# A change to a kernel

A Trainium2 kernel in Tile. Each change is traced through the code before it is run; then its result is given, and at the end why.

## The inputs

From the reference program:

~~~python
D_MODEL = 2048
BATCH = 1
SEQ = 256
DEPTH = 1
DEC_BATCH = 8
DEC_SEQ = 4
PAST_LEN = 2048
PAGE_SIZE = 128
A_WIDTH = D_MODEL // 2
N_HEADS_A = 4
DV_A = A_WIDTH // N_HEADS_A
DK_A = DV_A // 2
B_WIDTH = D_MODEL - A_WIDTH
DK_B = 128
N_HEADS_B = B_WIDTH // DK_B
DV_B = B_WIDTH // N_HEADS_B
D_FF = 5504
CONV_W = 3
CHUNK = 64
EPS = 1e-5
ALPHA = (2 * DEPTH) ** 0.25
BETA = (8 * DEPTH) ** -0.25
PROJ_SIZES = (N_HEADS_A * DK_A, N_HEADS_A * DK_A, A_WIDTH, N_HEADS_A, N_HEADS_A, A_WIDTH,
              N_HEADS_B * DK_B, N_HEADS_B * DK_B, B_WIDTH, B_WIDTH)
D_IN = sum(PROJ_SIZES)
kernel_name = 'hymba_mlstm_hgrn2_convffn_deepnorm_adaln_step'
_first_inputs = setup_inputs
_narrow_inputs = setup_inputs
~~~

The reference program's inputs, by name, type and shape:

~~~text
x_prompt: float32 [1, 256, 2048]
x_sample: float32 [8, 4, 2048]
state_mlstm_C: float32 [1, 8, 4, 128, 256]
state_mlstm_n: float32 [1, 8, 4, 128]
state_mlstm_m: float32 [1, 8, 4]
state_hgrn_S: float32 [1, 8, 8, 128, 128]
cache_ffn_conv: float32 [1, 8, 2, 5504]
c_prompt: float32 [1, 2048]
c_sample: float32 [8, 2048]
hgrn_lb_logits: float32 [2, 1024]
w_ada: float32 [1, 2048, 12288]
b_ada: float32 [1, 12288]
w_in: float32 [1, 2048, 7176]
b_gate_a: float32 [1, 2, 4]
norm_a: float32 [1, 1024]
norm_b: float32 [1, 1024]
w_out: float32 [1, 2048, 2048]
ln1_g: float32 [1, 2048]
ln1_b: float32 [1, 2048]
w_up: float32 [1, 2048, 11008]
conv_w: float32 [1, 3, 5504]
conv_b: float32 [1, 5504]
w_down: float32 [1, 5504, 2048]
ln2_g: float32 [1, 2048]
ln2_b: float32 [1, 2048]
~~~

## The kernel

This version passes the check below. Parts that the changes do not touch are left out, as marked.

~~~python
from contextlib import ExitStack
import numpy as np
import concourse.bacc as bacc
import concourse.bass as bass
import concourse.tile as tile
from concourse import mybir
from concourse.bass_utils import run_bass_kernel_spmd
F32 = mybir.dt.float32
F32R = mybir.dt.float32r
U8 = mybir.dt.uint8
AF = mybir.ActivationFunctionType
ALU = mybir.AluOpType
PSUM = bass.MemoryType.PSUM
P = 128
D = 2048
KT = 16
TP = 256
NB = 8
TS = 4
T = TP + NB * TS
SP0 = T - P
HA, HB = 4, 8
DVA = 256
DFF = 5504
NF = DFF // P
EPS = 1e-5
ALPHA = 2.0 ** 0.25
BIG = 3.0e38
GK = 8
NT = 72
NL = 3
NH = 4
NR = 4
NA = 3
WIDTH = 3
SPACING = 5
KG = (2, 2, 4, 4, 4)
NSPLIT = 28
NUP = 3
LEVELS = (1, 2, 4, 8, 16, 32, 64)
CHUNKS = (15, 14, 14)
PK = {}
_o = 0
for _n, _w in (("b_ada", 96), ("norm_a", 8), ("norm_b", 8), ("ln1_g", 16), ("ln1_b", 16), ("ln2_g", 16),
               ("ln2_b", 16), ("conv_w", 3 * NF), ("conv_b", NF), ("lb", 16)):
    PK[_n] = (_o, _o + _w)
    _o += _w
NPK = _o
CC = {}
_o = 0
for _n, _w in (("ident", P), ("i4", 32), ("ii4", 9), ("bm3", NB), ("cap", 416), ("dmask", T)):
    CC[_n] = (_o, _o + _w)
    _o += _w
NCC = _o
def _constants():
    c = np.zeros((P, NCC), np.float32)
    def put(name, a):
        c[: a.shape[0], CC[name][0]:CC[name][1]] = a
    p = np.arange(P)
    put("ident", np.eye(P, dtype=np.float32))
    t = np.arange(TP)
    tok = SP0 + p
    ts = TP + np.arange(NB * TS)
    same = (tok[:, None] >= TP) & ((tok[:, None] - TP) // TS == (ts[None, :] - TP) // TS)
# ... lines 65 to 69 left out
    put("i4", np.tile(np.eye(32, dtype=np.float32), (4, 1)))
    put("ii4", np.tile(np.eye(32, 9, dtype=np.float32), (4, 1)))
# ... lines 72 to 75 left out
    rows[:, 1] = np.where(first, -BIG, 0.0)
    lm = np.zeros((P, len(LEVELS), T // 2), np.float32)
    for i, m in enumerate(LEVELS):
        def pair(s, u):
            return (s // (2 * m) == u // (2 * m)) & (s % (2 * m) < m)
        r = p[p % (2 * m) >= m]
        lm[:, i, :P] = np.tile(pair(p[:, None], r[None, :]), (1, 2))
# ... lines 83 to 86 left out
WIN_ORDER = []
for _g in range(4):
    WIN_ORDER += [("a", _g), ("b", 2 * _g), ("b", 2 * _g + 1)]
Y_ORDER = [k for kind, h in WIN_ORDER for k in ((2 * h, 2 * h + 1) if kind == "a" else (8 + h,))]
O_QA, O_KA, O_VA, O_IA, O_FA, O_OA, O_FB, O_QB, O_VB, O_GB = (
    0, 512, 1024, 2048, 2052, 2056, 3080, 4104, 5128, 6152)
def head_cols(kind, h):
    if kind == "a":
        return [O_QA + h * P, O_KA + h * P, O_VA + h * DVA, O_VA + h * DVA + P, O_OA + h * DVA, O_OA + h * DVA + P]
    return [O_FB + h * P, O_QB + h * P, O_VB + h * P, O_GB + h * P]
class K:
    def __init__(self, ctx, tc, i, o):
        self.ctx, self.tc, self.nc, self.i, self.o = ctx, tc, tc.nc, i, o
        self.n = 0
    def nm(self, s):
        self.n += 1
        return f"{s}_{self.n}"
    def tt(self, out, a, b, op, eng=None):
        (eng or self.nc.vector).tensor_tensor(out=out, in0=a, in1=b, op=op)
    def stt(self, out, a, s, b, op0, op1):
        self.nc.vector.scalar_tensor_tensor(out=out, in0=a, scalar=s, in1=b, op0=op0, op1=op1)
    def tsc(self, out, a, s1, s2, op0, op1=None, eng=None):
        kw = {} if op1 is None else {"op1": op1}
        (eng or self.nc.vector).tensor_scalar(out=out, in0=a, scalar1=s1, scalar2=s2, op0=op0, **kw)
    def act(self, out, a, f, **kw):
        self.nc.scalar.activation(out, a, f, **kw)
    def mm(self, out, lhsT, rhs, start, stop, **kw):
        self.nc.tensor.matmul(out, lhsT, rhs, start=start, stop=stop, **kw)
    def ps(self, w, tag="sd"):
        return self.psum.tile([P, w], F32, tag=tag, name=self.nm(tag), bufs={"mm": 2, "ad": 1, "sd": 5}[tag])
    def t288(self, dt=F32):
        return self.misc.tile([P, T], dt, tag="t", name=self.nm("t"), bufs=NT)
    def pk(self, name, j, n=1):
        a = PK[name][0] + j
        return self.pks[:, a:a + n]
    def cst(self, name, rows=P):
        a, b = CC[name]
        return self.cs[:rows, a:b]
    def split(self, src, hi=None, lo=None):
        hi = self.t288(F32R) if hi is None else hi
        lo = self.t288(F32R) if lo is None else lo
        self.nc.scalar.copy(hi, src)
        self.tt(lo, src, hi.bitcast(F32), ALU.subtract)
        return hi, lo
    def queue_weights(self):
        i, q = self.i, []
        for g, ks in enumerate(KG):
            if g == len(KG) - 1:
                q.append(i["w_gate"])
            q += [i[f"w_in_a{g}"][p] for p in range(NSPLIT * ks // GK)]
# ... lines 137 to 139 left out
        q += [i["w_out_b"][z, p] for z in range(2) for p in range(KT // 2)]
        q += [i["w_up_a"][g, p] for g in range(4) for p in range(NUP)]
        j = 0
        for c, nk in enumerate(CHUNKS):
            for n in range(2 * max(j, NUP), 2 * (j + nk)):
                q += [i["w_up_b"][n - 2 * NUP][:, z * GK:(z + 1) * GK] for z in range(2)]
            j += nk
            for n in range(KT):
                q += [i[f"w_down{c}"][n][:, :GK], i[f"w_down{c}"][n][:, GK:]]
        self.wq = q
        self.w_raw, self.w_hi, self.w_lo, self.w_used = [], [], [], 0
    def load_to(self, n):
        while len(self.w_raw) < min(n, len(self.wq)):
            src = self.wq[len(self.w_raw)]
            raw = self.wp.tile([P, 1024], F32, tag="raw", name=self.nm("raw"), bufs=NR)
            w = int(np.prod(src.shape[1:]))
            self.nc.sync.dma_start(raw[:, :w], src.rearrange("p a c -> p (a c)") if len(src.shape) == 3
                                   else src.rearrange("p a b c -> p (a b c)"))
            self.w_raw.append((raw, w))
    def high_to(self, n):
        while len(self.w_hi) < min(n, len(self.wq)):
            self.load_to(len(self.w_hi) + 1)
            raw, w = self.w_raw[len(self.w_hi)]
            hi = self.wp.tile([P, 1024], F32R, tag="whi", name=self.nm("whi"), bufs=NH)
            self.nc.scalar.copy(hi[:, :w], raw[:, :w])
            self.w_hi.append(hi)
    def low_to(self, n):
        while len(self.w_lo) < min(n, len(self.wq)):
            self.high_to(len(self.w_lo) + 1)
            (raw, w), hi = self.w_raw[len(self.w_lo)], self.w_hi[len(self.w_lo)]
            lo = self.wp.tile([P, 1024], F32R, tag="wlo", name=self.nm("wlo"), bufs=NL)
            self.tt(lo[:, :w], raw[:, :w], hi[:, :w].bitcast(F32), ALU.subtract)
            self.w_lo.append(lo)
    def granule(self):
        n = self.w_used
        self.w_used += 1
        self.low_to(n + NL - 1)
        self.high_to(n + NH - 1)
        self.load_to(n + NL + NR - 1)
        return self.w_hi[n], self.w_lo[n]
    def products(self, ps, hl, c0, xs, first, last, w=P):
        hi, lo = hl
        for q, (xh, xl) in enumerate(xs):
            c = slice(c0 + q * w, c0 + (q + 1) * w)
            self.mm(ps, hi[:, c], xh, first and q == 0, False)
            self.mm(ps, hi[:, c], xl, False, False)
            self.mm(ps, lo[:, c], xh, False, last and q == len(xs) - 1)
    def project(self, xs):
        ps = self.ps(T, "mm")
        for k in range(0, len(xs), GK):
            part = xs[k:k + GK]
            self.products(ps, self.granule(), 0, part, k == 0, k + GK >= len(xs))
            self.slot()
        return ps
    def tick(self):
        for g in list(self.bg):
            if next(g, self) is self:
                self.bg.remove(g)
    def slot(self):
        self.tick()
        self.credit += self.rate
        while self.credit >= 1.0:
            self.credit -= 1.0
            self.ada_step()
        self.since += 1
        for g in list(self.active):
            if next(g, self) is self:
                self.active.remove(g)
    def later(self, *fs):
        def run():
            for f in fs:
                f()
                yield
        self.bg.append(run())
    def settle(self):
        while self.bg:
            self.tick()
    def ada_load(self, n):
        while len(self.ad_raw) < min(n, len(self.ad_order) * 4):
            s = len(self.ad_raw)
            raw = self.wp.tile([P, 4, 256], F32, tag="araw", name=self.nm("araw"), bufs=NA)
            blk, z = self.ad_order[s // 4]
            self.nc.sync.dma_start(raw, self.i["w_ada"][blk, z, s % 4])
            self.ad_raw.append(raw)
    def ada_step(self):
        s = self.ad_n
        if s >= 4 * len(self.ad_order):
            return
        self.ad_n += 1
        self.ada_load(s + NA)
        raw = self.ad_raw[s]
        g = s % 4
        if g == 0:
            if self.ad_pend is not None and self.ad_pend[0]:
                next(self.ad_pend[1])
            self.ad_ps = self.ps(256, "sd" if s // 4 % 2 and len(self.h) < KT else "ad")
        for q in range(4):
            self.mm(self.ad_ps[32 * q:32 * q + 32], self.csp[:, 4 * g + q, :], raw[:, q, :], g == 0, g == 3)
        if g == 3:
            self.ad_pend = [True, None]
            self.ad_pend[1] = self.ada_finish(*self.ad_order[s // 4], self.ad_ps, self.ad_pend)
            self.bg.append(self.ad_pend[1])
    def ada_finish(self, blk, z, ps, pend):
        sb = self.misc.tile([P, 256], F32, tag="adsb", name=self.nm("adsb"), bufs=2)
        self.nc.scalar.copy(sb, ps)
        pend[0] = False
        yield
        pt = self.ps(18)
        for q in range(2):
            self.mm(pt[:, 9 * q:9 * q + 9], sb[:, q * P:(q + 1) * P], self.cst("ii4"), True, True)
        yield
        j = 4 * blk + 2 * z
        m = self.mod[:, j:j + 2, :]
        self.tt(m, pt.rearrange("p (a b) -> p a b", b=9),
                self.pk("b_ada", j, 2).unsqueeze(2).to_broadcast([P, 2, 9]), ALU.add)
# ... lines 255 to 259 left out
    def mp(self, which, n):
        return self.mod[:, 16 * which + n, 0:1]
    def ms(self, which, n):
        return self.mod[:, 16 * which + n, 1:9].unsqueeze(2).to_broadcast([P, NB, TS])
    @staticmethod
    def smp(ap):
        return ap[:, TP:T].rearrange("p (b t) -> p b t", t=TS)
    def rstd_of(self, v, pool=False):
        r, q = self.t288(), self.t288()
        self.act(r, v, AF.Ln)
        self.act(r, r, AF.Exp, scale=-0.5)
        if pool:
            eng = self.nc.gpsimd
            self.tt(q, r, v, ALU.mult, eng=eng)
            self.tt(q, q, r, ALU.mult, eng=eng)
            self.tsc(q, q, -0.5, 1.5, ALU.mult, ALU.add, eng=eng)
            self.tt(r, r, q, ALU.mult, eng=eng)
            return r
        self.tt(q, r, v, ALU.mult)
        self.stt(q, q, -0.5, r, ALU.mult, ALU.mult)
        self.stt(r, q, 1.5, r, ALU.add, ALU.mult)
        return r
    def colsum(self, ps, t, k, n):
        j = 32 * (k % 4)
        self.mm(ps[j:j + 32], self.ones[:, :32], t, k < 4, k >= n - 4)
    def total(self, ps):
        sb = self.t288()
        self.nc.scalar.copy(sb, ps)
        out = self.ps(T)
        self.mm(out, self.ones, sb, True, True)
        return out
    def log1pexp(self, src):
        e = self.t288()
        self.act(e, src, AF.Abs)
        self.act(e, e, AF.Exp, scale=-1.0)
        self.act(e, e, AF.Ln, bias=1.0)
        return e
    def run(self):
        nc, tc, ctx, i = self.nc, self.tc, self.ctx, self.i
        self.misc = ctx.enter_context(tc.tile_pool(name="misc", bufs=1))
        self.wp = ctx.enter_context(tc.tile_pool(name="wp", bufs=1))
        self.psum = ctx.enter_context(tc.tile_pool(name="psum", bufs=1, space=PSUM))
        one = self.misc.tile
        self.cs = one([P, NCC], F32, name="cs")
        self.pks = one([P, NPK], F32, name="pks")
        self.mod = one([P, 96, 9], F32, name="mod")
        self.csp = one([P, KT, 32], F32, name="csp")
        self.lm = one([P, len(LEVELS), T // 2], U8, name="lm")
        self.ones = one([P, P], F32, name="ones")
        nc.gpsimd.memset(self.ones, 1.0)
        self.eps = one([P, 1], F32, name="eps")
        nc.gpsimd.memset(self.eps, EPS)
        nc.scalar.preload_act_table_set("natural_log_exp_and_others")
        self.queue_weights()
        self.active, self.bg, self.since, self.credit, self.rate = [], [], 99, 0.0, 0.0
        self.ad_order = [(b, z) for k in range(4) for z in range(2) for b in (k, 4 + k)]
        self.ad_order += [(b, z) for b in range(8, 24) for z in range(2)]
        self.ad_raw, self.ad_n, self.ad_pend, self.h = [], 0, None, []
        self.start()
        self.mixer()
        self.tail()
    def start(self):
        nc, i = self.nc, self.i
        ct = self.t288()[:, :KT * 9].rearrange("p (k c) -> p k c", c=9)
        nc.sync.dma_start(ct, i["ct"])
        xs = self.xs = [self.t288() for _ in range(KT)]
        for k in range(KT):
            nc.sync.dma_start(xs[k], i["xt"][:, k, :])
        self.ada_load(NA)
        a, b = CC["cap"][0], PK["b_ada"][1]
        nc.sync.dma_start(self.cs[:, :a], i["cst"][:, :a])
        nc.sync.dma_start(self.pks[:, :b], i["pk"][:, :b])
        nc.gpsimd.memset(self.csp, 0.0)
        e = self.t288()[:, :KT * 9].rearrange("p (k c) -> p k c", c=9)
        self.act(e, ct, AF.Abs)
        self.act(e, e, AF.Exp, scale=-1.0)
        self.act(e, e, AF.Ln, bias=1.0)
        self.stt(e, ct, 0.0, e, ALU.min, ALU.subtract)
        self.act(e, e, AF.Exp)
        self.tt(self.csp[:, :, 0:9], ct, e, ALU.mult)
        sm = self.ps(T)
        for k in range(KT):
            self.colsum(sm, xs[k], k, KT)
        mu = self.t288()
        self.tsc(mu, self.total(sm), 1.0 / (32 * D), None, ALU.mult)
        self.ada_step()
        self.ada_step()
        sq = self.ps(T)
        for k in range(KT):
            self.tt(xs[k], xs[k], mu, ALU.subtract, eng=nc.gpsimd if k % 3 == 2 else None)
            s = self.t288()
            if k % 4 == 3:
                self.tt(s, xs[k], xs[k], ALU.mult)
            else:
                self.act(s, xs[k], AF.Square)
            self.colsum(sq, s, k, KT)
            if k % 4 == 1:
                self.ada_step()
        var = self.t288()
        self.tsc(var, self.total(sq), 1.0 / (32 * D), EPS, ALU.mult, ALU.add)
# ... lines 360 to 363 left out
        for _ in range(2):
            self.tick()
            self.ada_step()
        k0, done = 0, 0
        for g, ks in enumerate(KG[:-1]):
            while len(self.h) < k0 + ks:
                self.tick()
            nj = GK // ks
            for p in range(NSPLIT // nj):
                hl = self.granule()
                for j in range(nj):
                    ps = self.ps(T, "sd" if j % 2 else "mm")
                    self.products(ps, hl, j * ks * P, self.h[k0:k0 + ks], True, True)
                    self.tick()
                    self.bg.append(self.partial(self.z[nj * p + j], ps, g == 0))
                for _ in range(2 if done < 13 or done % 3 == 0 else 1):
                    self.ada_step()
                done += 1
            k0 += ks
        while len(self.h) < KT:
            self.tick()
    def partial(self, a, ps, first):
        if first:
            self.nc.scalar.copy(a, ps)
        else:
            self.tt(a, a, ps, ALU.add)
        yield
    def hidden(self, k):
        x = self.xs[k]
        hf = self.t288()
        self.tt(x, x, self.rx, ALU.mult)
        self.tsc(hf[:, :TP], x[:, :TP], self.mp(1, k), self.mp(0, k), ALU.mult, ALU.add)
        self.tt(self.smp(hf), self.smp(x), self.ms(1, k), ALU.mult)
        self.tt(self.smp(hf), self.smp(hf), self.ms(0, k), ALU.add)
        yield
        self.h.append(self.split(hf))
    def mixer(self):
        nc, i = self.nc, self.i
        self.y = [None] * KT
        with self.tc.tile_pool(name="side", bufs=1) as side:
            self.side = side
            self.qm = []
            for j in range(2):
                t = side.tile([P, NB, 32], F32, name=f"qm{j}")
# ... lines 408 to 413 left out
            lmf = side.tile([P, len(LEVELS), T // 2], F32, tag="km", name="lmf", bufs=1)
# ... lines 415 to 418 left out
            ps = self.ps(T, "mm")
# ... lines 420 to 422 left out
            todo = []
            pend = [(kh, len(head_cols(*kh))) for kh in WIN_ORDER]
            have = []
            def ready(t):
                have.append(t)
                kh, n = pend[0]
                if len(have) == n:
                    todo.append((self.mlstm if kh[0] == "a" else self.hgrn, kh[1], list(have)))
                    have.clear()
                    pend.pop(0)
            def feed():
                if todo and g not in self.active and len(self.active) < WIDTH and self.since >= SPACING:
                    f, h, zs = todo.pop(0)
                    self.active.append(f(h, zs))
                    self.since = 0
            for p in range(NSPLIT // 2):
                hl = self.granule()
                for j in range(2):
                    ps = self.ps(T, "mm")
                    self.products(ps, hl, j * 512, self.h[12:], True, True)
                    self.tick()
                    self.later(lambda a=self.z[2 * p + j], ps=ps: (self.tt(a, a, ps, ALU.add), ready(a)))
                feed()
                self.slot()
            self.rate = 1.2
            slot = self.slot
            def fed():
                feed()
                slot()
            self.slot = fed
            for n in range(56 - NSPLIT):
                ps = self.project(self.h)
                a = self.t288()
                self.later(lambda a=a, ps=ps: (nc.scalar.copy(a, ps), ready(a)))
            self.r = []
            for n in range(KT):
# ... lines 459 to 462 left out
                nc.scalar.mul(x, x, ALPHA)
                self.later(lambda x=x, ps=ps, n=n: self.gated(x, ps, 2, n))
            self.bg.append(self.constants())
            for p in range(KT // 2):
                hl = self.granule()
                for j in range(2):
                    ps = self.ps(T, "mm")
                    self.products(ps, hl, j * 512, [self.y[k] for k in Y_ORDER[8:12]], True, True)
                    self.tick()
                    self.later(lambda n=2 * p + j, ps=ps: self.gated(self.r[n], ps, 2, n))
                self.slot()
            while todo or self.active:
                self.slot()
            self.settle()
            self.slot = slot
    def hgrn_lb(self):
        side = self.side
        self.lb = side.tile([P, HB], F32, name="lb")
        self.lb1 = side.tile([P, HB], F32, name="lb1")
        m = side.tile([P, HB], F32, name="lbm")
        e = side.tile([P, 2 * HB], F32, name="lbe")
        self.tt(m, self.pk("lb", 0, HB), self.pk("lb", HB, HB), ALU.max)
        for q in range(2):
            self.tt(e[:, q * HB:(q + 1) * HB], self.pk("lb", q * HB, HB), m, ALU.subtract)
# ... lines 487 to 491 left out
    def gates(self, ps):
        nc, i, side = self.nc, self.i, self.side
        H = HA
        row = lambda: self.t288()[:H]
        bg = side.tile([64, 1], F32, name="bg")
        nc.gpsimd.dma_start(bg, i["bg"])
        m0 = side.tile([H, NB], F32, name="m0")
# ... lines 499 to 502 left out
        rp = side.tile([P, T + 72], F32, name="rp")
        self.rp = rp
        nc.gpsimd.memset(rp, 0.0)
        self.em = side.tile([P, T], F32, name="em")
# ... lines 507 to 519 left out
        self.tt(L, L, e, ALU.subtract)
        self.stt(xf, xf, 0.0, L, ALU.min, ALU.subtract)
        b, g, gm, M = row(), row(), row(), row()
        nc.vector.tensor_tensor_scan(out=b, data0=rmul, data1=xf, initial=0.0, op0=ALU.mult, op1=ALU.add)
        yield
        self.tt(g, logi, b, ALU.subtract)
        nc.vector.tensor_copy(gm, g)
        self.tt(self.smp(gm)[:, :, 0], self.smp(g)[:, :, 0], m0, ALU.max)
        nc.vector.tensor_tensor_scan(out=M, data0=radd, data1=gm, initial=0.0, op0=ALU.add, op1=ALU.max)
        yield
        r4 = rp[:H]
        self.tsc(r4[:, :T], M, -1.0, None, ALU.mult)
        bc = lambda ap: ap.unsqueeze(2).to_broadcast([H, NB, TS])
        self.tt(r4[:, T:T + 32].rearrange("p (b t) -> p b t", t=TS), bc(m0), self.smp(M), ALU.subtract)
        self.tt(r4[:, T + 32:T + 40], m0, self.smp(M)[:, :, TS - 1], ALU.subtract)
# ... lines 535 to 543 left out
        mo = side.tile([H, 1 + NB], F32, name="mo")
# ... lines 545 to 555 left out
        self.gt = side.tile([P, 5, H], F32, name="gt")
        nc.vector.tensor_copy(self.gt, tp.rearrange("p (a b) -> p a b", b=H))
    def to_token_major(self, src, bank):
        for q, t0 in enumerate((0, P, SP0)):
            self.nc.tensor.transpose(bank[:, q * P:(q + 1) * P], src[:, t0:t0 + P], self.cst("ident"))
    def diagonal(self):
        qm = self.qm[self.nq % len(self.qm)]
        self.nq += 1
        qd = qm.rearrange("p b t -> p (b t)")
        return qm, bass.AP(tensor=qd.tensor, offset=qd.offset, ap=[qd.ap[0], [32 + TS, NB], [1, TS]])
    def carried(self, qm, st, w):
        cp = self.ps(w)
        for b in range(NB):
            j = 32 * (b % 4)
            self.mm(cp[j:j + 32], qm[:, b, :], st[:, b, :], b < 4, b >= 4)
        return cp
    def triple(self):
        return self.side.tile([P, 3, 32], F32, tag="tri", name=self.nm("tri"), bufs=5)
    @staticmethod
    def x3(ap):
        return ap.unsqueeze(1).to_broadcast([P, 3, 32])
    def stack(self, out, src):
        self.nc.tensor.transpose(out[:96], src.rearrange("p a b -> p (a b)"), self.cst("ident"))
    def stacked(self, tp, part):
        t = self.side.tile([96, P], F32R, tag="stk", name=self.nm("stk"), bufs=6)
        self.nc.scalar.copy(t, tp[:96])
        r = slice(32 * part, 32 * part + 32)
        self.tt(t[r], tp[r], t[r].bitcast(F32), ALU.subtract)
        return t
    def masked(self, t):
        vm = self.side.tile([96, NB, P], F32R, tag="km", name=self.nm("vm"), bufs=1)
        self.tt(vm, t.bitcast(F32).unsqueeze(1).to_broadcast([96, NB, P]),
                self.cst("bm3", 96).unsqueeze(2).to_broadcast([96, NB, P]), ALU.mult, eng=self.nc.gpsimd)
        return vm
    def outer(self, k3, vm, x):
        u = self.ps(512)
        self.mm(u, k3, vm[:, 4 * x:4 * x + 4, :], True, True)
        return u
    def update(self, st, decay, u, x):
        for b in range(4 * x, 4 * x + 4):
            self.stt(st(b), st(b), decay(b), u[:, (b % 4) * P:(b % 4 + 1) * P], ALU.mult, ALU.add)
    def mlstm(self, h, z):
        nc, side = self.nc, self.side
        q, k, v0, v1, o0, o1 = z
        SC = float(P) ** -0.5
        c0 = side.tile([P, NB, DVA + 1], F32, tag="c0", name=self.nm("c0"), bufs=1)
        nc.sync.dma_start(c0, self.i["c0"][h])
        vs = side.tile([P, 3, DVA + 1], F32, tag="vsa", name=self.nm("vs"), bufs=1)
# ... lines 604 to 617 left out
        dm = side.tile([P, 416], F32, tag="s416", name=self.nm("dm"), bufs=4)
        cap = self.cst("cap")
        for a, b, t0, g in ((0, TP, 0, 0), (TP, 384, P, 1), (384, 416, TP, 2)):
            self.stt(dm[:, a:b], bc[:, t0:t0 + b - a], self.gt[:, g, h:h + 1], cap[:, a:b], ALU.add, ALU.min)
        qm, qd = self.diagonal()
        self.stt(qd, self.smp(q), SC, bc[:, T:T + 32].rearrange("p (b t) -> p b t", t=TS), ALU.mult, ALU.mult)
        sc = side.tile([P, NB], F32, tag="sc", name=self.nm("sc"), bufs=2)
# ... lines 625 to 638 left out
        kw = side.tile([P, 2, P], F32, tag="kw", name=self.nm("kw"), bufs=2)
# ... lines 640 to 649 left out
        ci = side.tile([P, DVA + 1], F32, tag="cia", name=self.nm("ci"), bufs=1)
# ... lines 651 to 661 left out
        def attend(lhs, lci):
            o = self.ps(T)
            self.mm(o[:, 0:TP], lhs(0), s[:, 0:TP], True, False)
            self.mm(o[:, P:TP], lhs(1), s[:, TP:384], False, False)
            self.mm(o[:, TP:T], lhs(2), s[:, 384:416], False, False)
            self.mm(o[:, TP:T], lci, self.cst("i4"), False, True)
            return o
        den = attend(lambda a: self.ones, ci[:, DVA:DVA + 1].to_broadcast([P, P]))
        yield
        co = side.tile([P, DVA + 1], F32, tag="co", name=self.nm("co"), bufs=1)
# ... lines 672 to 674 left out
        self.act(rd, den, AF.Abs)
        self.stt(lse[0], o0, 0.0, lse[0], ALU.min, ALU.subtract)
        self.stt(lse[1], o1, 0.0, lse[1], ALU.min, ALU.subtract)
        for g in lse:
            self.act(g, g, AF.Exp)
# ... lines 680 to 682 left out
        yield
        self.tt(rd, rd, eb, ALU.max)
        nc.vector.reciprocal(rd, rd)
        ce = lambda e: lambda b: c0[:, b, e * P:(e + 1) * P]
        dc = lambda b: sc[:, b:b + 1]
        self.update(ce(0), dc, u, 0)
        os = [attend(lambda a, e=e: vs[:, a, e * P:(e + 1) * P], ci[:, e * P:(e + 1) * P]) for e in range(2)]
        yield
        hs, sqs = [], []
# ... lines 692 to 708 left out
        na = side.tile([P, 2 * NB], F32, tag="na", name=self.nm("na"), bufs=2)
# ... lines 710 to 728 left out
    def hgrn(self, h, z):
# ... lines 730 to 734 left out
        c, k = self.t288(), self.t288()
        self.stt(c, f, 0.0, lse, ALU.min, ALU.subtract)
        self.stt(k, f, 0.0, lse, ALU.max, ALU.add)
        self.act(c, c, AF.Exp)
        self.act(k, k, AF.Exp, scale=-1.0)
# ... lines 740 to 744 left out
        def v4(ap, m):
            w = T if m < TS else TP
            return ap[:, :w].rearrange("p (n z m) -> p n z m", z=2, m=m)
        xs = {}
        def decays(m):
            x = xs[m] = self.t288()
            c4, x4 = v4(c, m), v4(x, m)
            self.act(x4[:, :, 1, :], c4[:, :, 1, :], AF.Exp)
            if m == 1:
                nc.gpsimd.tensor_copy(x4[:, :, 0, :], v4(k, m)[:, :, 0, :])
            else:
                end = c4[:, :, 0, m - 1:m].to_broadcast(list(c4[:, :, 0, :].shape))
                self.tt(x4[:, :, 0, :], end, c4[:, :, 0, :], ALU.subtract)
                self.act(x4[:, :, 0, :], x4[:, :, 0, :], AF.Exp)
        def weigh(m):
            x4, c4 = v4(xs[m], m), v4(c, m)
            end = c4[:, :, 0, m - 1:m].to_broadcast(list(c4[:, :, 0, :].shape))
            self.tt(c4[:, :, 1, :], c4[:, :, 1, :], end, ALU.add)
            self.tt(x4[:, :, 1, :], x4[:, :, 1, :], v4(q, m)[:, :, 1, :], ALU.mult)
            if m > 1:
                self.tt(x4[:, :, 0, :], x4[:, :, 0, :], v4(k, m)[:, :, 0, :], ALU.mult, eng=nc.gpsimd)
        def scores(m):
            x = xs.pop(m)
            if m == P:
                p = self.ps(P)
                self.mm(p, x[:, :P], x[:, P:TP], True, True)
                return p
            w = (T if m < TS else TP) // 2
            p = self.ps(w)
            x4 = v4(x, m)
# ... lines 775 to 780 left out
        def select(m, p):
            as3 = lambda ap: ap.rearrange("p (n m) -> p n m", m=m)
            w = (T if m < TS else TP) // 2
            nc.vector.copy_predicated(v4(a, m)[:, :, 1, :], as3(self.lm[:, LEVELS.index(m), :w]), as3(p))
        vs = side.tile([P, 3, P], F32, tag="vs", name=self.nm("vs"), bufs=WIDTH)
# ... lines 786 to 790 left out
        a = side.tile([P, 416], F32, tag="s416", name=self.nm("a"), bufs=4)
# ... lines 792 to 801 left out
        eb = side.tile([P, 2, NB, TS], F32, tag="eb", name=self.nm("eb"), bufs=WIDTH)
# ... lines 803 to 805 left out
        s0 = side.tile([P, NB, P], F32, tag="s0", name=self.nm("s0"), bufs=2)
# ... lines 807 to 827 left out
        ci = side.tile([P, P], F32, tag="ci", name=self.nm("ci"), bufs=WIDTH)
# ... lines 829 to 845 left out
        yield
        st = lambda b: s0[:, b, :]
        dc = lambda b: eb[:, 0, b, TS - 1:TS]
        select(32, p)
        weigh(P)
# ... lines 851 to 863 left out
        nc.scalar.copy(a[:, T:T + P], p)
        self.stt(lg, g, 0.0, lg, ALU.min, ALU.subtract)
        self.act(lg, lg, AF.Exp)
        kt = self.ps(TP)
        for x in range(2):
            nc.tensor.transpose(kt[:, x * P:(x + 1) * P], kw[:, x * P:(x + 1) * P], self.cst("ident"))
        yield
        kwt = side.tile([P, 2, P], F32, tag="kw", name=self.nm("kwt"), bufs=2)
        nc.scalar.copy(kwt, kt.rearrange("p (a b) -> p a b", b=P))
        self.tt(lg, lg, g, ALU.mult, eng=nc.gpsimd)
        o = self.ps(T)
        a0 = bass.AP(tensor=a.tensor, offset=a.offset, ap=[a.ap[0], [T, 2], [1, P]])
        self.mm(o[:, 0:TP], vs[:, 0, :], a0, True, False)
        self.mm(o[:, P:TP], vs[:, 1, :], a[:, P:TP], False, False)
        self.mm(o[:, TP:T], vs[:, 2, :], a[:, TP:T], False, False)
        self.mm(o[:, TP:T], ci, self.cst("i4"), False, True)
        yield
        of, sq = self.t288(), self.t288()
        nc.scalar.copy(of, o)
        self.act(sq, of, AF.Square)
        sn = self.ps(P)
        self.mm(sn, kwt[:, 0, :], vs[:, 0, :], True, False)
        self.mm(sn, kwt[:, 1, :], vs[:, 1, :], False, True)
        yield
        so = side.tile([P, P], F32, tag="so", name=self.nm("so"), bufs=1)
        nc.scalar.copy(so, sn)
        nc.gpsimd.dma_start(self.o["sp"][h], so)
        ss = self.ps(T)
        self.mm(ss, self.ones, sq, True, True)
        yield
        var = self.t288()
        self.tsc(var, ss, 1.0 / P, EPS, ALU.mult, ALU.add)
        rs = self.rstd_of(var, pool=True)
        yield
        y = self.t288()
        self.stt(y, of, self.pk("norm_b", h), rs, ALU.mult, ALU.mult)
        self.tt(y, y, lg, ALU.mult)
        self.y[8 + h] = self.split(y)
    def gated(self, r, src, which, n):
        self.stt(r[:, :TP], src[:, :TP], self.mp(which, n), r[:, :TP], ALU.mult, ALU.add)
        t = self.side_t()
        self.tt(t, self.smp(src), self.ms(which, n), ALU.mult)
        self.tt(self.smp(r), self.smp(r), t, ALU.add)
    def side_t(self):
        return self.misc.tile([P, NB, TS], F32, tag="gt", name=self.nm("gt"), bufs=3)
    def moments(self, ws, wq, st):
        nc, r = self.nc, self.r
        pv = self.ps(T)
        for n in range(4):
            while st["ready"] <= n:
                yield
            self.colsum(pv, r[n], n, 4)
        yield
        sb = self.t288()
        nc.scalar.copy(sb, pv)
        yield
        p = self.ps(T)
        self.mm(p, self.ones, sb, True, True)
        yield
        piv = self.t288()
        nc.scalar.mul(piv, p, 1.0 / (32 * 4 * P))
        yield
        s1, s2 = st["sums"] = self.ps(T), self.ps(T)
        squared, centred, k, done = [], 0, 0, 0
        while done < KT:
            for n, s in squared:
                q = slice(32 * (n % 4), 32 * (n % 4) + 32)
                self.mm(s1[q], ws(n), r[n], n < 4, n >= KT - 4)
                self.mm(s2[q], wq(n), s, n < 4, n >= KT - 4)
                done += 1
            squared = []
            while k < min(centred, st["ready"]) and len(squared) < 2:
                s = self.t288()
                self.act(s, r[k], AF.Square)
                squared.append((k, s))
                k += 1
            for eng in (nc.vector, nc.gpsimd):
                if centred < KT:
                    self.tt(r[centred], r[centred], piv, ALU.subtract, eng=eng)
                    centred += 1
            yield
    def closing(self, n, ps, which, st):
        self.gated(self.r[n], ps, which, n)
        yield
        st["ready"] = n + 1
    def pick(self, src, w=None, tag="sd"):
        p = self.ps(T, tag)
        w = self.cst("i4")[:, 0:1] if w is None else w
        self.mm(p, w.to_broadcast([P, P]), src, True, True)
        return p
    def rsqrt(self, v, eps, between=None):
        r, q = self.t288(), self.t288()
        self.act(r, v, AF.Ln, bias=eps)
        self.act(r, r, AF.Exp, scale=-0.5)
        if between:
            between()
        self.stt(q, v, eps, r, ALU.add, ALU.mult)
        self.stt(q, q, -0.5, r, ALU.mult, ALU.mult)
        self.stt(r, q, 1.5, r, ALU.add, ALU.mult)
        return r
    def deviation(self, a1, a2):
        d, v = self.t288(), self.t288()
        self.nc.scalar.mul(d, a1, 1.0 / D)
        self.act(v, a1, AF.Square, scale=1.0 / D)
        self.stt(v, a2, 1.0 / D, v, ALU.mult, ALU.subtract)
        return d, v
    def constants(self):
        nc, one = self.nc, self.misc.tile
        X = mybir.AxisListType.X
# ... lines 973 to 990 left out
            nc.vector.tensor_copy(w[:, :, 1], gz)
            self.tt(q[:, :, 1], gz, gz, ALU.mult)
            self.stt(w[:, :, 2], gz, 2.0, gz, ALU.mult, ALU.mult)
            self.stt(w[:, :, 3], gz, 2.0, bz, ALU.mult, ALU.mult)
        t = self.t288()[:, :4 * KT].rearrange("p (a k) -> p a k", k=KT)
        nc.vector.tensor_copy(t[:, 0], g)
        self.tt(t[:, 1], g, g, ALU.mult)
        self.stt(t[:, 2], g, 2.0, self.bm, ALU.mult, ALU.mult)
        self.tt(t[:, 3], self.bm, self.bm, ALU.mult)
        nc.vector.tensor_reduce(out=self.kd, in_=t, axis=X, op=ALU.add)
        kp = self.ps(4)
        self.mm(kp, self.ones, self.kd, True, True)
        yield
        self.tsc(self.kd, kp, -1.0 / D, None, ALU.mult)
        i4 = self.cst("i4")
        for w, c in ((1, 0), (2, 1), (3, 2)):
            self.stt(self.k4[:, w:w + 1], i4[:, 0:1], self.kd[:, c:c + 1], i4[:, w:w + 1], ALU.mult, ALU.add)
        self.tsc(self.kd[:, 3:4], kp[:, 3:4], 1.0 / D, EPS, ALU.mult, ALU.add)
    def norms(self):
        nc, r = self.nc, self.r
        s1, s2 = self.sums
        c1, c2 = self.t288(), self.t288()
        nc.scalar.copy(c1, s1)
        nc.vector.tensor_copy(c2, s2)
        a1, a2 = self.pick(c1), self.pick(c2)
        col = lambda t, w: t[:, w:w + 1]
        a4, a5 = self.pick(c2, col(self.cst("i4"), 1)), self.pick(c1, col(self.k4, 2))
        a3, a6 = self.pick(c1, col(self.k4, 1)), self.pick(c1, col(self.k4, 3), "mm")
        for _ in range(4):
            self.ada_step()
        d, v = self.deviation(a1, a2)
        def f0(k):
            self.tt(r[k], r[k], d, ALU.subtract, eng=nc.gpsimd)
        def f1(k):
            self.stt(r[k], r[k], self.pk("ln1_g", k), r1, ALU.mult, ALU.mult)
        for k in range(3):
            f0(k)
        e4 = self.t288()
        def between():
            self.tt(e4, a5, d, ALU.mult)
            self.tt(e4, a4, e4, ALU.subtract)
        r1 = self.rsqrt(v, self.eps, between)
        self.tick()
        m2, q = self.t288(), self.t288()
        self.stt(m2, a3, 1.0 / D, r1, ALU.mult, ALU.mult)
        self.act(q, m2, AF.Square)
        self.tt(e4, e4, r1, ALU.mult)
        self.tt(e4, e4, a6, ALU.add)
        self.tt(e4, e4, r1, ALU.mult)
        self.stt(q, e4, 1.0 / D, q, ALU.mult, ALU.subtract)
        r2 = self.rsqrt(q, self.kd[:, 3:4], lambda: [f1(k) for k in range(2)])
        for _ in range(4):
            self.ada_step()
        h2, ts, hf = self.h2, {}, {}
        def f2(k):
            t = ts[k] = self.t288()
            self.stt(t, r[k], self.bm[:, k:k + 1], m2, ALU.add, ALU.subtract)
            self.tt(t, t, r2, ALU.mult)
        def f3(k):
            t = ts.pop(k)
            h = hf[k] = self.t288()
            self.act(h[:, :TP], t[:, :TP], AF.Identity, scale=self.mp(4, k), bias=self.mp(3, k))
            u = self.side_t()
            self.tt(u, self.smp(t), self.ms(4, k), ALU.mult, eng=nc.gpsimd)
            self.tt(self.smp(h), u, self.ms(3, k), ALU.add, eng=nc.gpsimd)
            self.act(r[k], r[k], AF.Identity, scale=ALPHA, bias=self.ba[:, k:k + 1])
        ups = [self.ps(T, "sd" if n % 2 or n > 2 else "mm") for n in range(2 * NUP)]
        base = self.w_used
        todo = [(0, z, p) for z in range(2) for p in range(NUP)] + [(g, 2, p) for g in range(1, 4) for p in range(NUP)]
        self.low_to(base + NUP)
        def product():
            g, z, p = todo.pop(0)
            if z == 2:
                hl, k, nk = self.granule(), 4 * g, 4
            else:
                n = base + p
                hl, k, nk = (self.w_hi[n], self.w_lo[n]), 2 * z, 2
                self.w_used += z
            for j in range(2):
                self.products(ups[2 * p + j], hl, j * 512 + k % 4 * P, h2[k:k + nk], k == 0, k + nk == KT)
        for s in range(KT + 10):
            for f, lag in ((f0, 3), (f1, 2), (f2, 0), (f3, -1)):
                if (3 if f is f0 else 2 if f is f1 else 0) <= s + lag < KT:
                    f(s + lag)
            if 2 <= s < KT + 2:
                h2.append(self.split(hf.pop(s - 2)))
            for _ in range(3 if todo and todo[0][0] == 0 else 1):
                if todo and len(h2) >= 4 * todo[0][0] + (4 if todo[0][1] else 2):
                    product()
            self.tick()
        assert not todo
        return ups
    def tail(self):
        nc, i, r = self.nc, self.i, self.r
        with self.tc.tile_pool(name="fin", bufs=1) as fin:
            st = {"ready": 0}
            pad = lambda ws: lambda n: ws[n // 8][:, n % 8, :]
            self.bg.append(self.moments(pad(self.ws), pad(self.wsq), st))
            for p in range(KT // 2):
                hl = self.granule()
                for j in range(2):
                    ps = self.ps(T, "mm")
                    self.products(ps, hl, j * 512, [self.y[k] for k in Y_ORDER[12:]], True, True)
                    self.tick()
                    self.bg.append(self.closing(2 * p + j, ps, 2, st))
                while self.ad_n < min(8 * 20, 8 * 20 - 14 + 2 * p):
                    self.ada_step()
            while self.ad_n % 4:
                self.ada_step()
            self.settle()
            self.sums = st["sums"]
            self.h2 = h2 = []
            ups = self.norms()
            self.rate = 0.5
            cache = fin.tile([P, NF, NB, 2], F32, name="cache")
            nc.gpsimd.dma_start(cache, i["cache"])
            co = fin.tile([P, NF, 18], F32, name="convo")
            W = TP + 6 * NB
            exts = []
            for j in range(3):
                e = fin.tile([P, W + 2], F32, name=f"ext{j}")
                nc.gpsimd.memset(e[:, 0:2], 0.0)
                exts.append(e)
            def convolve(j, pa, cv, wait=0):
                for _ in range(wait):
                    yield
                ext = exts[j % 3]
                se = ext[:, 2 + TP:].rearrange("p (b t) -> p b t", t=6)
                nc.gpsimd.tensor_copy(se[:, :, 0:2], cache[:, j])
                nc.scalar.copy(ext[:, 2:2 + TP], pa[:, :TP])
                nc.vector.tensor_copy(se[:, :, 2:6], self.smp(pa))
                yield
                self.tsc(cv, ext[:, 0:W], self.pk("conv_w", j), self.pk("conv_b", j), ALU.mult, ALU.add)
                self.stt(cv, ext[:, 1:1 + W], self.pk("conv_w", NF + j), cv, ALU.mult, ALU.add)
                self.stt(cv, ext[:, 2:2 + W], self.pk("conv_w", 2 * NF + j), cv, ALU.mult, ALU.add)
                nc.gpsimd.tensor_copy(co[:, j, 0:2], ext[:, TP:TP + 2])
                nc.gpsimd.tensor_copy(co[:, j, 2:18].rearrange("p (b t) -> p b t", t=2), se[:, :, 4:6])
                yield
                self.act(cv, cv, AF.Gelu)
            def gate(j, cv, pu, ff, wait=0):
                for _ in range(wait):
                    yield
                f = self.t288()
                self.tt(f[:, :TP], cv[:, :TP], pu[:, :TP], ALU.mult)
                cs = bass.AP(tensor=cv.tensor, offset=cv.offset + TP + 2, ap=[cv.ap[0], [6, NB], [1, TS]])
                self.tt(self.smp(f), cs, self.smp(pu), ALU.mult)
                yield
                ff[j] = (self.split(f, *(fin.tile([P, T], F32R, tag="ff", name=self.nm("ff"), bufs=31) for _ in range(2))))
            j0 = 0
            for ci, nk in enumerate(CHUNKS):
                ff = [None] * nk
                for j in range(j0, j0 + nk):
                    cv = fin.tile([P, W], F32, tag="cv", name=self.nm("cv"), bufs=3)
                    if j < NUP:
                        self.bg.append(convolve(j, ups[2 * j], cv, j))
                        self.bg.append(gate(j, cv, ups[2 * j + 1], ff, j + 3))
                        if j == 0:
                            self.tick()
                        continue
                    pa = self.project(h2)
                    self.bg.append(convolve(j, pa, cv))
                    pu = self.project(h2)
                    self.bg.append(gate(j - j0, cv, pu, ff))
                last = ci == len(CHUNKS) - 1
                if ci == 0:
                    while self.ad_n < 8 * 24:
                        self.ada_step()
                if last:
                    st = {"ready": 0}
                    one = lambda n: self.ones[:, :32]
                    self.bg.append(self.moments(one, one, st))
                for n in range(KT):
                    ps = self.ps(T, "mm")
                    self.products(ps, self.granule(), 0, ff[:GK], True, False)
                    self.slot()
                    if n == 0:
                        while None in ff:
                            self.tick()
                    self.products(ps, self.granule(), 0, ff[GK:], False, True)
                    self.slot()
                    if last:
                        self.bg.append(self.closing(n, ps, 5, st))
                    else:
                        self.later(lambda n=n, ps=ps: self.gated(r[n], ps, 5, n))
                j0 += nk
            self.settle()
            nc.gpsimd.dma_start(self.o["conv"], co)
            nc.scalar.preload_act_table_set("natural_log_exp_and_others")
            c1, c2 = self.t288(), self.t288()
            nc.scalar.copy(c1, st["sums"][0])
            nc.vector.tensor_copy(c2, st["sums"][1])
            d, v = self.deviation(self.pick(c1), self.pick(c2))
            rs = self.rsqrt(v, self.eps)
            eng = [nc.gpsimd if k % 3 == 2 else nc.vector for k in range(KT)]
            def scale(k):
                self.tt(r[k], r[k], rs, ALU.mult, eng=eng[k])
            self.tt(d, d, rs, ALU.mult)
            for k in range(3):
                scale(k)
            for k in range(KT):
                self.tt(r[k], r[k], d, ALU.subtract, eng=eng[k])
                if k + 3 < KT:
                    scale(k + 3)
                g, b = self.pk("ln2_g", k), self.pk("ln2_b", k)
                if k > 10 and k % 2:
                    self.tsc(r[k], r[k], g, b, ALU.mult, ALU.add)
                else:
                    self.act(r[k], r[k], AF.Identity, scale=g, bias=b)
                nc.sync.dma_start(self.o["y"][:, k, :], r[k])
def _tiles(w, ncol):
    k = w.shape[0] // P
    return np.ascontiguousarray(w.reshape(k, P, ncol, P).transpose(2, 1, 0, 3))
def _features(a):
    a = np.asarray(a)
    f = a.shape[-1]
    a = a.reshape(a.shape[:-1] + (f // P, P))
    n = a.ndim
    return np.ascontiguousarray(a.transpose((n - 1, n - 2) + tuple(range(n - 2))))
def prepare(inp):
# ... lines 1210 to 1241 left out
    arr["w_up_a"] = np.ascontiguousarray(
        wu[:2 * NUP].reshape(NUP, 2, P, 4, 4, P).transpose(3, 0, 2, 1, 4, 5))
    arr["w_up_b"] = np.ascontiguousarray(wu[2 * NUP:])
    k0 = 0
    for c, nk in enumerate(CHUNKS):
# ... lines 1247 to 1267 left out
OUTS = {
# ... lines 1269 to 1271 left out
def build(arr):
    nc = bacc.Bacc("TRN2", target_bir_lowering=False, num_devices=1)
    i = {k: nc.dram_tensor(k, v.shape, mybir.dt.from_np(v.dtype), kind="ExternalInput").ap() for k, v in arr.items()}
    o = {k: nc.dram_tensor("o_" + k, s, F32, kind="ExternalOutput").ap() for k, s in OUTS.items()}
    with tile.TileContext(nc) as tc:
        with tc.manual_schedule(), ExitStack() as ctx:
            K(ctx, tc, i, o).run()
    return nc
# ... lines 1280 to 1292 left out
def kernel(**inputs):
    arr = prepare(inputs)
    nc = build(arr)
    r = run_bass_kernel_spmd(nc, [arr], core_ids=[0])
    return finish({k: r.results[0]["o_" + k] for k in OUTS})
~~~

## The check

Each version is built for the chip and then run in the instruction-level simulator with its race detector on. The run must end, and the outputs must be finite and agree with the reference within bounds. A version can fail by a data race, a semaphore race, a deadlock, NaN or inf, wrong values, a read of memory that it has not written, or a refusal by the build. The simulator fills memory that was never written with NaN and refuses most reads of bytes that still belong to an earlier tile. Tile gives a tile its slot at its first write; tiles of one tag take their slots in the order in which the code first writes them, while other ready work may be reordered; a deadlock over slots is found when the kernel is built. The race detector takes semaphore waits and drains, with what follows from them, as order. Queue order serves between TensorE's matmuls and transposes, except in the row-tile case below; on another engine it does not order a compute instruction's write after an earlier compute instruction's read, whatever the distance. It also counts as data races, when nothing orders them, two engines on one PSUM bank and 32-partition quadrant, reads included; two matmuls from different row tiles of one tiling mode into one bank and quadrant; and two Pool instructions in which different Q7 cores both read or both write the same 16 partitions, the cores being counted from each operand's start partition. A wait on an engine's compute instruction covers its earlier compute instructions. Most reads of SBUF or PSUM bytes last written under another tensor's name are refused, padding included.

## Change 1, to the kernel above

~~~diff
--- before.py
+++ after.py
@@ -32,6 +32,7 @@
 NH = 4
 NR = 4
 NA = 3
+NPRE = 12
 WIDTH = 3
 SPACING = 5
 KG = (2, 2, 4, 4, 4)
@@ -217,13 +218,19 @@
     def ada_load(self, n):
         while len(self.ad_raw) < min(n, len(self.ad_order) * 4):
             s = len(self.ad_raw)
-            raw = self.wp.tile([P, 4, 256], F32, tag="araw", name=self.nm("araw"), bufs=NA)
+            ahead = 0 <= s - 8 * 20 < NPRE
+            if not ahead and s >= (self.ad_n if s < 8 * 20 else max(self.ad_n, 8 * 20 + NPRE)) + NA:
+                break
+            if ahead:
+                raw = self.pre.tile([P, 4, 256], F32, tag="apre", name=self.nm("apre"), bufs=NPRE)
+            else:
+                raw = self.wp.tile([P, 4, 256], F32, tag="araw", name=self.nm("araw"), bufs=NA)
             blk, z = self.ad_order[s // 4]
             self.nc.sync.dma_start(raw, self.i["w_ada"][blk, z, s % 4])
             self.ad_raw.append(raw)
     def ada_step(self):
         s = self.ad_n
-        if s >= 4 * len(self.ad_order):
+        if s >= self.ad_stop:
             return
         self.ad_n += 1
         self.ada_load(s + NA)
@@ -315,6 +322,7 @@
         self.ad_order = [(b, z) for k in range(4) for z in range(2) for b in (k, 4 + k)]
         self.ad_order += [(b, z) for b in range(8, 24) for z in range(2)]
         self.ad_raw, self.ad_n, self.ad_pend, self.h = [], 0, None, []
+        self.ad_stop = 8 * 20 - 4
         self.start()
         self.mixer()
         self.tail()
@@ -895,6 +903,7 @@
         self.tsc(var, ss, 1.0 / P, EPS, ALU.mult, ALU.add)
         rs = self.rstd_of(var, pool=True)
         yield
+        yield
         y = self.t288()
         self.stt(y, of, self.pk("norm_b", h), rs, ALU.mult, ALU.mult)
         self.tt(y, y, lg, ALU.mult)
@@ -1016,8 +1025,12 @@
         col = lambda t, w: t[:, w:w + 1]
         a4, a5 = self.pick(c2, col(self.cst("i4"), 1)), self.pick(c1, col(self.k4, 2))
         a3, a6 = self.pick(c1, col(self.k4, 1)), self.pick(c1, col(self.k4, 3), "mm")
-        for _ in range(4):
-            self.ada_step()
+        self.low_to(self.w_used + NUP)
+        def unit(n=3):
+            self.tick()
+            for _ in range(n):
+                self.ada_step()
+        unit(4)
         d, v = self.deviation(a1, a2)
         def f0(k):
             self.tt(r[k], r[k], d, ALU.subtract, eng=nc.gpsimd)
@@ -1030,7 +1043,7 @@
             self.tt(e4, a5, d, ALU.mult)
             self.tt(e4, a4, e4, ALU.subtract)
         r1 = self.rsqrt(v, self.eps, between)
-        self.tick()
+        unit(4)
         m2, q = self.t288(), self.t288()
         self.stt(m2, a3, 1.0 / D, r1, ALU.mult, ALU.mult)
         self.act(q, m2, AF.Square)
@@ -1038,9 +1051,9 @@
         self.tt(e4, e4, a6, ALU.add)
         self.tt(e4, e4, r1, ALU.mult)
         self.stt(q, e4, 1.0 / D, q, ALU.mult, ALU.subtract)
+        unit(3)
         r2 = self.rsqrt(q, self.kd[:, 3:4], lambda: [f1(k) for k in range(2)])
-        for _ in range(4):
-            self.ada_step()
+        unit(4)
         h2, ts, hf = self.h2, {}, {}
         def f2(k):
             t = ts[k] = self.t288()
@@ -1057,7 +1070,6 @@
         ups = [self.ps(T, "sd" if n % 2 or n > 2 else "mm") for n in range(2 * NUP)]
         base = self.w_used
         todo = [(0, z, p) for z in range(2) for p in range(NUP)] + [(g, 2, p) for g in range(1, 4) for p in range(NUP)]
-        self.low_to(base + NUP)
         def product():
             g, z, p = todo.pop(0)
             if z == 2:
@@ -1082,7 +1094,8 @@
         return ups
     def tail(self):
         nc, i, r = self.nc, self.i, self.r
-        with self.tc.tile_pool(name="fin", bufs=1) as fin:
+        with self.tc.tile_pool(name="pre", bufs=1) as self.pre:
+            self.ad_stop = 8 * 24
             st = {"ready": 0}
             pad = lambda ws: lambda n: ws[n // 8][:, n % 8, :]
             self.bg.append(self.moments(pad(self.ws), pad(self.wsq), st))
@@ -1093,14 +1106,14 @@
                     self.products(ps, hl, j * 512, [self.y[k] for k in Y_ORDER[12:]], True, True)
                     self.tick()
                     self.bg.append(self.closing(2 * p + j, ps, 2, st))
-                while self.ad_n < min(8 * 20, 8 * 20 - 14 + 2 * p):
+                while self.ad_n < min(8 * 20, 8 * 20 - 4 + 2 * p):
                     self.ada_step()
-            while self.ad_n % 4:
-                self.ada_step()
+                self.ada_load(8 * 20 + min(NPRE + NA, 2 * p))
             self.settle()
             self.sums = st["sums"]
             self.h2 = h2 = []
             ups = self.norms()
+        with self.tc.tile_pool(name="fin", bufs=1) as fin:
             self.rate = 0.5
             cache = fin.tile([P, NF, NB, 2], F32, name="cache")
             nc.gpsimd.dma_start(cache, i["cache"])
@@ -1166,6 +1179,8 @@
                     if n == 0:
                         while None in ff:
                             self.tick()
+                        if last:
+                            nc.scalar.preload_act_table_set("natural_log_exp_and_others")
                     self.products(ps, self.granule(), 0, ff[GK:], False, True)
                     self.slot()
                     if last:
@@ -1175,7 +1190,6 @@
                 j0 += nk
             self.settle()
             nc.gpsimd.dma_start(self.o["conv"], co)
-            nc.scalar.preload_act_table_set("natural_log_exp_and_others")
             c1, c2 = self.t288(), self.t288()
             nc.scalar.copy(c1, st["sums"][0])
             nc.vector.tensor_copy(c2, st["sums"][1])
~~~

### Trace

1. The hunks, in order.
 - `NPRE = 12` is a new constant.
 - `ada_load` gets an `ahead` branch (tag `apre`, pool `self.pre`, 12 buffers of 4096 bytes per partition) and a `break`. `ada_step` stops at `self.ad_stop`.
 - `run` sets `ad_stop = 156`.
 - `hgrn` gets one more `yield` before `y`.
 - `norms` moves `low_to` up and replaces 4+4 steps and one tick by `unit` calls of 4, 4, 3 and 4. These touch tags `araw`, `ad`, `sd`, `adsb`, `wlo` and `whi`.
 - `tail` opens pool `pre` around the first part, sets `ad_stop = 192`, uses new step targets, drops the `% 4` loop, calls `ada_load` ahead, and opens `fin` only after `pre` closes.
 - The preload of the activation set moves into chunk 2 at `n == 0`.

2. Stream length. `ad_order` has 16 + 32 = 48 entries, so there are 192 granules, equal to `8 * 24`. `ahead` covers granules 160 to 171, exactly 12 tiles for 12 buffers, so no `apre` tile ever waits for another `apre` tile.

3. Can `ada_load` be called for `self.pre` before the pool exists? With `ad_stop` 156 the last step before `tail` is s = 155, which calls `ada_load(158)`. The largest index is 157, below 160. The first calls, `ada_load(NA)` with `ad_n` 0, load 0, 1 and 2, and the break needs s >= 3. This closes.

4. The tail loop by hand, with `ad_n` 156 on entry and length 158.
 - p=0: the target is 156, so no step. `ada_load(160)` loads 158 (158 < 159), whose slot was tile 155's and is already consumed. At 159 it meets `159 >= 156 + 3` and breaks.
 - p=1: steps 156 and 157. Then `ada_load(162)` loads whatever is missing of 159, 160 and 161, the last two into `apre`.
 - p=2: steps 158 and 159, `ad_n` 160, which is the cap. `ada_load(164)`.
 - p=6: up to 172. p=7: `ada_load(174)` loads 172 and 173 into `araw`, in the slots of 157 and 158. Their matmuls were emitted at p=1 and p=2.
 If `ad_n` came in below 156, the `while` at p=0 raises it to 156. No DMA waits for a matmul that comes later in the code.

5. Was the dropped `while self.ad_n % 4` needed? `ad_n` ends at 160, a multiple of 4, and the finish appended at step 159 is drained by the ticks of p=3 and p=4. Granules below 160 are blocks 0 to 19, modulations 0 to 4. `norms` reads 3 and 4 through `f3`, so both are written before it. `gated(..., 2, n)` in the mixer needs blocks 8 to 11, granules below 96. By the printed loops, `start` alone issues about 70 steps and the mixer runs at 1.2 per slot, so the cap of 156 lies beyond that need. Part of `constants` is left out; its printed lines use no modulation.

6. The units in `norms`. The total is 4+4+3+4 = 15 steps, 160 to 174, leaving `ad_n` 175. Step 172 calls `ada_load(175)` and loads 174 in the slot of 159. Step 173 loads 175 in the slot of 172, and step 174 loads 176 in the slot of 173; both of those are consumed in code order. The break limits (176 and above) are never hit, so `self.ad_raw[s]` always exists.

7. PSUM tag `ad` has one buffer. Step 160 opens it and 163 appends finish A. The tick of unit 2 copies it out, then 164 opens the next. Unit 3's tick copies B, then 168 opens C. Step 171 in unit 4 closes C, and 172 finds `ad_pend[0]` true, so `next(self.ad_pend[1])` copies first. Each reopening follows the copy. `adsb` has 2 buffers; when C copies, A and B have both been read by their `pt` matmuls.

8. PSUM tag `sd` has five buffers. `a1, a2, a4, a5, a3` occupy all five once `c1`, `c2` have read the sums. Does some tick ask for `pt = self.ps(18)` while they are live? Unit 1 ticks an empty list. Unit 2 only copies. Before unit 3, `deviation` reads a1 and a2, `between` reads a4 and a5, and `m2` reads a3. Only then does A take a `pt`. B takes one in unit 4, C at s = 0 of the loop. `ups` needs four `sd` slots, but its first write is in `product()`, which needs two entries in `h2`, so s = 3. By the printed lines of `ada_finish`, C has added its result at s = 1. Lines 255 to 259 are left out. This closes on the printed lines.

9. After `norms`, step 175 has g = 3 and uses the `ad_ps` opened at 172, still live. Its finish takes an `sd` buffer while ups 1, 3, 4 and 5 hold at most four. Nothing else in chunk 0 but the later finishes takes `sd`. The `ci == 0` loop runs to 192 before any `gated(..., 5, n)`.

10. Moved `low_to(self.w_used + NUP)`. `w_used` does not change before `base = self.w_used`, so the tiles are the same. Granule base-1 had lows to base and highs to base+1. The call adds lows base+1 and base+2, the latter in the slot of base-1, whose products are emitted in the p=7 trip. Nothing in the units allocates `wlo` or `whi`.

11. Space and reuse.
 - `pre` is 12 × 4096 = 49152 bytes. `fin` is 2752 + about 3104 + 3 × about 1248 + 3 × 1216 + 31 × 1152 = 48960. The first part of the tail may thus peak 192 bytes above the old tail.
 - The printed `misc` tiles sum to about 97.4 KB, `wp` to 57344, and the tiles for `constants` perhaps 4.4 KB, giving about 208300 against about 212800. The allocations in `constants` are partly unseen.
 - The mixer's `side` pool closes the doubt. Its printed tags (8224 for `c0`, 8192 for `s0`, 6656 for `s416`, 4608 for `vs`, 4096 for `km`, 3084 for `vsa`, 3072 for `stk` and the rest) exceed 51000, above 49152, over the same two pools.

12. Lifetime across pools. All 12 `apre` tiles are read by step 171 inside `norms`, before `pre` closes. `norms` touches no `fin` tile. `cache`, `ext` and `ff` are written only afterwards, and Tile orders them behind the matmul reads. `pre` DMAs land over old `side` bytes with the same tracking. Every element of an `apre` tile is written by its DMA under its own name before `raw[:, q, :]` is read.

13. The preload. At `n == 0` of the last chunk `while None in ff` has run, and `ff[j]` is set only after its `AF.Gelu` has been emitted, so no Gelu follows. Later ScalarE work is copies, `Square`, the final `Ln`, `Exp` and `Identity`. The Trainium skill (ScalarE: Activation LUTs) says cheap functions sit in every set and that the named set holds both exp and ln.

14. The extra `yield` in `hgrn`. It keeps `of`, `lg` and `rs` one slot longer, holds no PSUM tile (`ss` was read by `var`), and delays `y[8+h]`. Could a `None` reach `project`? The last of the first eight entries is head b3, queued at the end of the 14-trip loop, and 56 slots of projection follow. b5 is ready after 14 projections, some 28 slots plus the y loop before its use. The remaining heads are covered by `while todo or self.active`. Could tag `t` (72) or `sd` run out because later heads start at shifted offsets? `h` takes 32 and pending columns up to 28, so the count is tight. Parts of `mlstm`, `hgrn` and `mixer` are left out, so the total cannot be formed. The shift is one slot per head and late in its life, when few tiles are held. This stays a residual risk of a slot deadlock at build, with no printed line showing it.

15. Weighing. No certain fault appears. The riskiest new access is the reuse of `araw` slots by 172 to 174 after the gap, closed by `ad_n` reaching 160 at p=2, and the reuse of the `pre` bytes by `fin`, closed by the 15 steps passing 171. The residue is slot pressure after the extra `yield`. The forecast is a pass.

Verdict before the run: it passes the check (chance of passing: 80 in 100).

### Result

The version passed the check.

## Why change 1 passed

A near version deadlocked:

~~~text
DeadlockException: Deadlock detected!
Tile araw_1725_8851 (needed by I-8852, InstDMACopy from kernel.py::226) is waiting for a slot of tag 'araw' of pool 'wp' (bufs=3); all of that tag's slots are held by araw_1624_8308, araw_1633_8360, araw_1724_8849.
Tile mm_1772_9066 (needed by I-9067, InstMatmult from kernel.py::115) is waiting for a slot of tag 'mm' of pool 'psum' (bufs=2); all of that tag's slots are held by mm_1760_9016, mm_1768_9045.
If the tiles on a line above must be live at the same time, raise bufs= for their tag or give some of them another tag.
  line 1302, in kernel: nc = build(arr)
  line 1283, in build: with tile.TileContext(nc) as tc:
~~~

From that version to this one (the hunks that bear on the fault; 6 others are left out):

~~~diff
--- before.py
+++ after.py
@@ -219,5 +219,8 @@
         while len(self.ad_raw) < min(n, len(self.ad_order) * 4):
             s = len(self.ad_raw)
-            if 0 <= s - 8 * 20 < NPRE:
+            ahead = 0 <= s - 8 * 20 < NPRE
+            if not ahead and s >= (self.ad_n if s < 8 * 20 else max(self.ad_n, 8 * 20 + NPRE)) + NA:
+                break
+            if ahead:
                 raw = self.pre.tile([P, 4, 256], F32, tag="apre", name=self.nm("apre"), bufs=NPRE)
             else:
@@ -1100,7 +1107,7 @@
                     self.tick()
                     self.bg.append(self.closing(2 * p + j, ps, 2, st))
-                while self.ad_n < min(8 * 20, 8 * 20 - 14 + 2 * p):
+                while self.ad_n < min(8 * 20, 8 * 20 - 4 + 2 * p):
                     self.ada_step()
-                self.ada_load(8 * 20 + min(NPRE, 2 * p))
+                self.ada_load(8 * 20 + min(NPRE + NA, 2 * p))
             self.settle()
             self.sums = st["sums"]
~~~

The place most easily broken is the tail's look-ahead on tag `araw`, which has three buffers. The mixer stops at `ad_stop` 156, with granules 156 and 157 already loaded. At p=0 the call for 160 loads 158, and 159 would need the slot of 156. The new guard stops there: with s = 159 and `ad_n` = 156, `s >= 156 + NA` holds and `break` follows. The later target `8 * 20 - 4 + 2 * p` runs steps 156 and 157 at p=1, so 159 is loaded only after 156's matmuls are emitted.

The near version had no such guard and the target `8 * 20 - 14 + 2 * p`, which asks for no step past 156 until p=6. At p=0 it put the DMA of 159 on the sync queue. The message fits: `araw_1725_8851` waits while `araw_1624_8308`, `araw_1633_8360` and `araw_1724_8849` (likely 156, 157, 158) hold the tag. Weight loads behind that DMA likely never issue, so the `mm` tiles are not finished and `mm_1772_9066` waits too.

Deciding rule, from the message and the code: a tile's slot is free only after its readers, so under `tc.manual_schedule()`, where each engine issues its instructions in the order written, its successor must not be queued ahead of work those readers depend on. The kernel before the change loaded only to s+2 from step s. Whether the guard or the target alone suffices was not run.

On a chip. No chip run of this version is shown, and a pass in the simulator leaves that open.

The trace in hindsight. Step 4 decided it: at p=0 "it meets `159 >= 156 + 3` and breaks", and the steps at p=1 and p=2 free the slots that 159, 172 and 173 take. That is the near version's fault, avoided. Step 6's 15 steps, 160 to 174, recount correctly. Steps 5, 8 and 14 leaned partly on left-out lines, and step 11 on a rough size for `constants`. Step 14 also estimated slot pressure after the extra `yield` without a total. The pass settles that no slot deadlock and no space refusal occur in this version; it does not measure the margin. The near version's message does not bear on the `yield`, the `unit` counts or the moved `low_to`.

To carry over. When loads are issued ahead of a paused consumer, compare the highest index loaded with the consumer's counter plus the tag's buffers at each trip, starting with the first trip in which the consumer does not advance.
